# A change to a kernel

A Trainium2 kernel in raw Bass. Each change is traced through the code before it is run; then its result is given, and at the end why.

## The inputs

From the reference program:

~~~python
D_MODEL = 1024
BATCH = 1
SEQ = 512
DEPTH = 2
N_MIXERS = 2
D_FF = 2816
EPS = 1e-6
A_HEADS = 4
A_DK = 128
A_DV = 256
A_QK = A_HEADS * A_DK
A_V = A_HEADS * A_DV
A_CONV = 4
A_CHUNK = 64
A_PROJ = 2 * A_QK + 2 * A_V + 2 * A_HEADS
B_HEADS = 4
B_DH = 128
B_DV = 2 * B_DH
B_QK = B_HEADS * 2 * B_DH
B_V = B_HEADS * B_DV
B_PROJ = 2 * B_QK + B_V
ROPE_THETA = 500000.0
ROPE_DIM = B_DH // 4
Q_BLOCK = 128
N_A = (DEPTH + 1) // 2
N_B = DEPTH // 2
kernel_name = "hybrid_mlstm_diffattn_macaron_adaln"
_drawn_inputs = setup_inputs
def setup_inputs(seed: int = 0) -> dict:
    key = jax.random.key(seed)
    ks = jax.random.split(key, 24)
    f32 = jnp.float32
    def nrm(k, shape, scale):
        return jax.random.normal(k, shape, f32) * scale
    x = nrm(ks[0], (BATCH, SEQ, D_MODEL), 1.0)
    c = nrm(ks[1], (BATCH, D_MODEL), 1.0)
    offs = jax.random.randint(ks[2], (BATCH, 1), 0, 1024, dtype=jnp.int32)
    positions = (offs + jnp.arange(SEQ, dtype=jnp.int32)[None, :]).astype(jnp.int32)
    ada_w = nrm(ks[3], (DEPTH, D_MODEL, 9 * D_MODEL), 0.3 * D_MODEL ** -0.5)
    ada_base = jnp.zeros((DEPTH, 3, 3, D_MODEL), f32).at[:, :, 2, :].set(1.0)
    ada_b = (ada_base + nrm(ks[4], (DEPTH, 3, 3, D_MODEL), 0.02)).reshape(DEPTH, 9 * D_MODEL)
    norm_g = 1.0 + nrm(ks[5], (DEPTH, 3, D_MODEL), 0.02)
    ffn_w13 = nrm(ks[6], (DEPTH, 2, D_MODEL, 2 * D_FF), D_MODEL ** -0.5)
    ffn_w2 = nrm(ks[7], (DEPTH, 2, D_FF, D_MODEL), D_FF ** -0.5)
    a_w_in = nrm(ks[8], (N_A, D_MODEL, A_PROJ), D_MODEL ** -0.5)
    a_conv_w = nrm(ks[9], (N_A, A_CONV, 2 * A_QK), A_CONV ** -0.5)
    a_conv_b = nrm(ks[10], (N_A, 2 * A_QK), 0.02)
    i_bias = nrm(ks[11], (N_A, A_HEADS), 0.1)
    f_bias = jnp.linspace(3.0, 6.0, A_HEADS, dtype=f32)[None, :] + nrm(ks[12], (N_A, A_HEADS), 0.1)
    a_b_if = jnp.concatenate([i_bias, f_bias], axis=-1)
    a_norm_g = 1.0 + nrm(ks[13], (N_A, A_V), 0.02)
    a_w_out = nrm(ks[14], (N_A, A_V, D_MODEL), A_V ** -0.5)
    b_w_in = nrm(ks[15], (N_B, D_MODEL, B_PROJ), D_MODEL ** -0.5)
    b_lam = nrm(ks[16], (N_B, 4, B_DH), 0.1)
    b_norm_g = 1.0 + nrm(ks[17], (N_B, B_DV), 0.02)
    b_w_out = nrm(ks[18], (N_B, B_V, D_MODEL), B_V ** -0.5)
    final_g = 1.0 + nrm(ks[19], (D_MODEL,), 0.02)
    return {"x": x, "c": c, "positions": positions, "ada_w": ada_w, "ada_b": ada_b,
            "norm_g": norm_g, "ffn_w13": ffn_w13, "ffn_w2": ffn_w2,
            "a_w_in": a_w_in, "a_conv_w": a_conv_w, "a_conv_b": a_conv_b, "a_b_if": a_b_if,
            "a_norm_g": a_norm_g, "a_w_out": a_w_out,
            "b_w_in": b_w_in, "b_lam": b_lam, "b_norm_g": b_norm_g, "b_w_out": b_w_out,
            "final_g": final_g}
def setup_inputs(seed=0):
    import zlib
    import numpy as np
    out = dict(_drawn_inputs(seed))
    spreads = {}
    factors = {'a_conv_b': 8.0, 'a_norm_g': 12.773, 'b_norm_g': 23.937, 'final_g': 7.907}
    for name, (base, spread) in spreads.items():
        noise = np.random.default_rng([zlib.crc32(name.encode()), seed]).standard_normal(out[name].shape)
        drawn = base * np.exp(spread * noise) if base else spread * noise
        out[name] = __import__('jax').numpy.asarray(drawn.astype(out[name].dtype))
    for name, factor in factors.items():
        out[name] = (out[name] * factor).astype(out[name].dtype)
    return out
~~~

## The kernel

This version passes the check below. Parts that the changes do not touch are left out, as marked.

~~~python
import math
from contextlib import ExitStack
import numpy as np
import concourse.bass as bass
from concourse import mybir
F32 = mybir.dt.float32
F32R = mybir.dt.float32r
I32 = mybir.dt.int32
ALU = mybir.AluOpType
ACT = mybir.ActivationFunctionType
AX = mybir.AxisListType
P = 128
D = 1024
S = 512
FF = 2816
KT = D // P
FT = FF // P
ST = S // P
HEADS = 4
# ... lines 20 to 30 left out
SLOTS = 4
# ... lines 32 to 49 left out
T_A = more_uses(T_F0, *[N13 // 4] * 4)
T_A_OUT = more_uses(T_A, 10, 10, 10, 10)
# ... lines 52 to 58 left out
O_A = more_uses(O_F0, 5, 4)
O_A_OUT = more_uses(O_A, HEADS, HEADS)
# ... lines 61 to 71 left out
Q_A = Q_F0 + 2 * KT
Q_A_OUT = Q_A + 2 * KT
Q_F1 = Q_A_OUT + KT
Q_F2 = Q_F1 + 2 * KT
Q_B = Q_F2 + 2 * KT
Q_B_OUT = Q_B + 2 * KT
# ... lines 78 to 104 left out
def build_trunk(nc, xT, c_row, cols, gate_bias, rope_rows, positions, ada, w13, w2, wa, wb, out):
    ctx = ExitStack()
    with ctx:
        def sem(name):
            return ctx.enter_context(nc.semaphore(name))
        top = [(nc.sbuf_base + 63) // 64 * 64]
        def at(name, shape, dt, offset):
            return nc.alloc_sbuf_tensor_at(name, shape, dt, offset=offset)
# ... lines 113 to 117 left out
        h_hi = place("h_hi", [P, KT, S], F32R)
        h_lo = place("h_lo", [P, KT, S], F32R)
# ... lines 120 to 122 left out
        buf = [place(f"buf{i}", [P, S]) for i in range(2)]
# ... lines 124 to 126 left out
        ada_region = top[0]
        ada_raw = [place(f"ada_raw{i}", [P, 1024]) for i in range(2)]
        cond = place("cond", [P, D])
        region = top[0]
# ... lines 131 to 169 left out
        early_ada, x_sq = carve(
            [("early_ada", [P, EARLY * KT, 1024]), ("x_sq", [P, KT, S])],
            region, region_end)
        a_qk, a_v, a_o, a_h, neg_m, exp_m = carve(
            [("a_qk", [P, 8, S]), ("a_v", [P, ST, 1024]), ("a_o", [P, 8, S]), ("a_h", [P, 8, S]),
             ("neg_m", [P, HEADS, S]), ("exp_m", [P, HEADS, S])], region, region_end)
# ... lines 176 to 181 stand in the diff
             ("b_rot", [ROPE_DIM, S]), ("b_tmp", [ROPE_DIM, S])], region, region_end)
        b_at = (b_at0, b_at1)
        b_p0, b_p1, b_cos, b_sin = carve(
            [("b_p0", [P, 2, S]), ("b_p1", [P, 2, S]), ("b_cos", [ROPE_DIM, S]), ("b_sin", [ROPE_DIM, S])],
            ada_region, region)
        b_p = (b_p0, b_p1)
        trig_a, trig_b = carve([("trig_a", [ROPE_DIM, S]), ("trig_b", [ROPE_DIM, S])], ada_region, region)
        pos_i = at("pos_i", [ROPE_DIM, S], I32, ada_region + 4096)
        acc = ctx.enter_context(nc.psum_tensor("acc", [P, 4, S], F32))
        outp = ctx.enter_context(nc.psum_tensor("outp", [P, 2, S], F32))
        stat = ctx.enter_context(nc.psum_tensor("stat", [P, S], F32))
        aux = ctx.enter_context(nc.psum_tensor("aux", [P, S], F32))
# ... lines 194 to 196 left out
        unit_done = sem("unit_done")
# ... lines 198 to 209 left out
        act_hi_ready = sem("act_hi_ready")
        act_lo_ready = sem("act_lo_ready")
# ... lines 212 to 218 left out
        c_loaded = sem("c_loaded")
# ... lines 220 to 240 left out
        av_done = sem("av_done")
        den_read = sem("den_read")
# ... lines 243 to 247 left out
        a_std_ready = sem("a_std_ready")
        a_inv_ready = sem("a_inv_ready")
        a_inv_spread = sem("a_inv_spread")
        a_factor_ready = sem("a_factor_ready")
# ... lines 252 to 283 left out
        def _(sp):
# ... lines 285 to 346 left out
            sp.wait_ge(av_done, HEADS)
# ... lines 348 to 379 left out
        def _(pe):
            def three(bank, a_hi, a_lo, b_hi, b_lo, start, stop):
                pe.matmul(bank, a_hi, b_hi, start=start, stop=False)
                pe.matmul(bank, a_hi, b_lo, start=False, stop=False)
                return pe.matmul(bank, a_lo, b_hi, start=False, stop=stop)
            def block_of(s, n):
                return w_hi[s][:, n * P:(n + 1) * P], w_lo[s][:, n * P:(n + 1) * P]
# ... lines 387 to 389 left out
            def unit(base, more, bank):
                pe.wait_ge(lo_ready, base + more + 1)
                for k in range(KT):
                    last = three(bank, *block_of(base % SLOTS, k), h_hi[:, k, :], h_lo[:, k, :],
                                 k == 0, k == KT - 1)
                last.then_inc(unit_done, 1)
            def first_group(U, T, n):
                def product(s, k, half):
                    t = tok(half)
                    last = three(acc[:, s, t], *block_of((U + s) % SLOTS, k),
                                 h_hi[:, k, t], h_lo[:, k, t], k == 0, k == KT - 1)
                    if half == 1 and k == KT - 1:
                        last.then_inc(unit_done, 1)
                for half in range(2):
                    for k in range(KT):
                        pe.wait_ge(act_lo_ready, Q_IN[n] + 8 * half + k + 1)
                        for s in range(2):
                            if half == 0 and k == 0:
# ... lines 408 to 439 stand in the diff
                    u = U + m
                    s = u % SLOTS
                    pe.wait_ge(lo_ready, u + 1)
                    for tt in range(ST):
                        if m == 0:
                            take_acc(T, first + tt)
                        for k in (2 * m, 2 * m + 1):
                            last = v_product(acc[:, tt, :], tt, k, s)
                        if m == 3 and tt < ST - 1:
                            last.then_inc(v_tile_done, 1)
                    last.then_inc(unit_done, 1)
# ... lines 451 to 454 left out
            def norm_sum(n, half):
                r = n - 1
                pe.wait_ge(sq_added, ADD_BASE[r] + 1 + (KT if half == 0 else SQUARES[r]))
                for j in (2 * half, 2 * half + 1):
                    last = pe.matmul(stat[:, j:j + 1], sumsq[:, j * P:(j + 1) * P], ones[:, 0:1],
                                     start=True, stop=True)
                last.then_inc(stat_done, 1)
            def first_norm_sum(half):
                pe.wait_ge(sq_done, KT)
                for j in (2 * half, 2 * half + 1):
                    for k in range(KT):
                        last = pe.matmul(stat[:, j:j + 1], x_sq[:, k, j * P:(j + 1) * P], ones[:, 0:1],
                                         start=k == 0, stop=k == KT - 1)
                last.then_inc(stat_done, 1)
            def spread_rstd(n, half):
                pe.wait_ge(rstd_ready, 2 * n + half + 1)
                pe.matmul(rstd_bank(half), ones[:, :], rstd[:, tok(half)], start=True, stop=True)\
                  .then_inc(rstd_spread, 1)
            def ffn(p):
                U, T, W = U_FFN[p], T_FFN[p], U_FFN[p] + N13
# ... lines 475 to 479 left out
                def out_tile(j, bank, t, use, more=0, hold=False, between=lambda m: None):
                    pe.wait_ge(out_free[bank], O_FFN[p][bank] + 1 + use + more)
                    for m in range(4):
# ... lines 483 to 485 left out
                        for b in range(W2_SPLIT[m]):
                            kt = W2_START[m] + b
                            last = three(outp[:, bank, t], *block_of(base % SLOTS, b),
                                         g_hi[:, kt, t], g_lo[:, kt, t], kt == 0, kt == FT - 1)
                        if not hold:
                            last.then_inc(unit_done, 1)
                        elif m == 3:
                            last.then_inc(half_done, 1)
# ... lines 494 to 501 left out
                def norm_first_half(m):
                    if m == 0:
                        norm_sum(n, 0)
                    if m == 1:
                        spread_rstd(n, 0)
                out_tile(KT - 1, 0, tok(1), KT // 2, between=norm_first_half)
# ... lines 508 to 514 stand in the diff
                        if half and s < 6:
                            pe.wait_ge(out_free[s - 4], O[s - 4] + 1)
                            bank = outp[:, s - 4, t]
                        else:
                            take_acc(T, s + 4 * half)
                            bank = acc[:, s % 4, t]
                        pe.wait_ge(lo_ready, U + s + 1)
                        for k in range(KT):
                            if half and s == 4 and k == 5:
# ... lines 524 to 531 stand in the diff
                first_group(U, T, 1)
                for s in range(4, 8):
                    take_acc(T, s)
                    unit(U + s, 0, acc[:, s % 4, :])
                unit(U + 8, 0, aux[:, :])
# ... lines 537 to 544 left out
                def spread_row(row, first):
                    for h in range(HEADS):
                        take_acc(T, first + h)
                        pe.matmul(acc[:, h, :], select[:, h, :], rows[:, row, :], start=True, stop=True)\
                          .then_inc(spread_done, 1)
                def scores(h):
                    for j in range(ST):
# ... lines 552 to 563 stand in the diff
                        for d in range(2):
                            c0 = h * DV + d * P
                            last = pe.matmul(outp[:, d, j * P:S], a_v[:, j, c0:c0 + P], w,
                                             start=j == 0, stop=j == ST - 1)
                    last.then_inc(av_done, 1)
                def head_sum(h, bank):
                    pe.wait_ge(a_pair_ready, h + 1)
                    for j in range(ST):
                        last = pe.matmul(bank[:, ST * h + j:ST * h + j + 1],
                                         a_qk[:, h, j * P:(j + 1) * P], ones[:, 0:1], start=True, stop=True)
                    last.then_inc(a_ss_done, 1)
                def spread_inverse(h, bank):
                    pe.wait_ge(a_inv_ready, h + 1)
                    pe.matmul(bank, ones[:, :], neg_m[:, h, :], start=True, stop=True)\
                      .then_inc(a_inv_spread, 1)
                pe.wait_ge(m_rows_ready, 1)
                for j in range(ST):
                    last = pe.transpose(stat[:, 4 * j:4 * j + 4], rows[:, 2, j * P:(j + 1) * P],
                                        ident[0:HEADS, 0:HEADS])
                last.then_inc(u_turned, 1)
# ... lines 584 to 595 left out
                mix(1)
                o_tile(4)
                scores(3)
                o_tile(5)
                mix(2)
                take_acc(T, 40 + 2)
# ... lines 602 to 628 stand in the diff
                v_half(U + 4, T, 4)
                def chunk(c):
                    bank = acc[:, c % 2, :]
                    take_acc(T, 4 * (2 + c // 2) + c % 2)
                    if c < 12:
                        unit(U + 8 + c, 0, bank)
                        return
                    for k in range(KT):
                        u = U + 20 + k // 2
                        pe.wait_ge(lo_ready, u + 1)
                        last = v_product(bank, c - 12, k, u % SLOTS)
                        if c == 15 and k % 2:
                            last.then_inc(unit_done, 1)
                    if c < 15:
                        last.then_inc(v_part_done, 1)
# ... lines 644 to 652 left out
                def turn(n):
# ... lines 654 to 656 left out
                    for j in range(i + 1):
                        last = pe.transpose(outp[:, n % 2, j * P:(j + 1) * P],
                                            b_p[n % 2][:, 0, j * P:(j + 1) * P], ident[:, :])
                    last.then_inc(turned, 1)
                def mix(h):
# ... lines 662 to 670 left out
                    for d in range(2):
                        bank = head_bank(h, d)
                        c0 = h * DV + d * P
                        for j in range(ST):
                            last = pe.matmul(bank[:, j * P:S], b_v[:, j, c0:c0 + P],
                                             b_at[h % 2][:, j, j * P:S], start=j == 0, stop=j == ST - 1)
                    last.then_inc(pv_done, 1)
                def head_sum(h):
                    pe.wait_ge(b_pair_ready, h + 1)
                    for j in range(ST):
                        last = pe.matmul(stat[:, ST * h + j:ST * h + j + 1],
                                         b_qk[:, 2 * h, j * P:(j + 1) * P], ones[:, 0:1], start=True, stop=True)
                    last.then_inc(b_ss_done, 1)
                def spread_inverse(h):
                    pe.wait_ge(b_inv_ready, h + 1)
                    if h:
                        pe.wait_ge(b_factor_ready, h)
                    pe.matmul(aux[:, :], ones[:, :], b_qk[:, 8 + 2 * h, :], start=True, stop=True)\
                      .then_inc(b_inv_spread, 1)
# ... lines 690 to 703 stand in the diff
                for s in range(2):
                    for k in range(2):
                        out_product(U + 24, T_B_OUT, Q_B_OUT, s, k)
                turn(15)
                for s in range(2, 4):
                    for k in range(2):
                        out_product(U + 24, T_B_OUT, Q_B_OUT, s, k)
# ... lines 711 to 718 stand in the diff
            pe.matmul(aux[:, 0:2], ones[:, :], lam_mul[:, :], start=True, stop=True).then_inc(lam_sum_done, 1)
            pe.wait_ge(lam_exp_ready, 1)
            first_norm_sum(0)
            first_norm_sum(1)
            spread_rstd(0, 0)
# ... lines 724 to 729 left out
        @block.scalar
        def _(act):
            def high_part(base, more=0, n=1024):
                act.wait_ge(raw_loaded[base % RAWS], 16 * (base // RAWS + 1) + (16 // RAWS) * more)
                if base >= SLOTS:
# ... lines 735 to 744 stand in the diff
                ins.then_inc(act_hi_ready, 1)
            def root(n, half):
                act.wait_ge(stat_done, 2 * n + half + 1 if n else 2)
                act.activation(std_col[:, 2 * half:2 * half + 2], stat[:, 2 * half:2 * half + 2], ACT.Sqrt,
                               bias=eps[:, 0:1], scale=1.0 / D).then_inc(std_ready, 1)
# ... lines 750 to 776 left out
            def ffn(p):
                U, T, r = U_FFN[p], T_FFN[p], N_FFN[p]
                def step(i, more):
                    for j in range(2):
                        u, f = U + 4 * i + 2 * j, 2 * i + j
                        F = FT * p + f
                        act.wait_ge(unit_done, u + 1 + 4 * more)
# ... lines 784 to 789 left out
                        dst = g_hi[:, f, :] if isinstance(more, int) else \
                            g_hi[:, bass.ds(2 * more + f, 1), :].rearrange("p a s -> p (a s)")
                        act.activation(dst, buf[j][:, :], ACT.Copy).then_inc(g_hi_ready, 1)
# ... lines 793 to 808 left out
                def last_tile(half):
                    bank = 1 - half
                    act.wait_ge(out_free[bank], O_FFN[p][bank] + 1 + KT // 2 + half)
# ... lines 812 to 818 left out
            def out_projection(U, T, O, r):
# ... lines 820 to 823 left out
                def last_tile(o, half):
                    if half and o < 6:
                        act.wait_ge(out_free[o - 4], O[o - 4] + 2)
# ... lines 827 to 832 left out
            def mixer_a():
                U, T = U_A, T_A
                for t in range(8):
                    high_part(U + t + 4)
                    read_out(act, T, t)
                    act.activation(a_qk[:, t, :], buf[t % 2][:, :], ACT.Silu).then_inc(a_qk_ready, 1)
# ... lines 839 to 842 left out
                act.activation(rows[:, 6, :], rows[:, 5, :], ACT.Ln, bias=1.0).then_inc(f_log_ready, 1)
# ... lines 844 to 847 left out
                def keep_rows(n, dst):
                    for h in range(HEADS):
                        act.wait_ge(spread_done, 4 * n + h + 1)
                        act.activation(dst[:, h, :], acc[:, h, :], ACT.Copy).then_inc(acc_free[h], 1)
                def o_gate(t):
                    act.wait_ge(unit_done, U + 17 + t + 1)
                    act.activation(a_o[:, t, :], stat[:, :], ACT.Tanh, scale=0.5).then_inc(a_o_ready, 1)
                def decays(h):
                    act.wait_ge(diag_ready, h + 1)
                    if h >= 2:
                        act.wait_ge(av_done, h - 1)
                    for j in range(ST):
                        u = u_col[:, 4 * j + h:4 * j + h + 1]
                        o = WT_OFF[j]
                        ins = act.activation(a_wt[h % 2][:, o:o + P], buf[h % 2][:, j * P:(j + 1) * P],
                                             ACT.Exp, bias=u)
                        if j < ST - 1:
                            ins = act.activation(a_wt[h % 2][:, o + P:o + S - j * P],
                                                 neg_m[:, h, (j + 1) * P:S], ACT.Exp, bias=u)
                    ins.then_inc(decay_ready, 1)
# ... lines 868 to 872 left out
                def head_root(h, n, bank):
                    act.wait_ge(a_ss_done, h + n)
                    cs = slice(ST * h, ST * (h + n))
                    act.activation(head_std[:, cs], bank[:, cs], ACT.Sqrt, bias=eps[:, 0:1], scale=1.0 / DV)\
                       .then_inc(a_std_ready, n)
                def keep_factor(h, bank):
                    act.wait_ge(a_inv_spread, h + 1)
                    act.activation(exp_m[:, h, :], bank, ACT.Copy).then_inc(a_factor_ready, 1)
                keep_rows(0, neg_m)
                decays(0)
                o_gate(0)
                high_part(U + 21)
                keep_rows(1, exp_m)
# ... lines 886 to 893 stand in the diff
                high_part(U + 24)
                decays(3)
                o_gate(4)
                high_part(U + 25)
                head_square(1)
                o_gate(5)
                high_part(U + 26)
                head_root(0, 2, acc[:, 2, :])
                head_square(2)
                o_gate(6)
# ... lines 904 to 923 stand in the diff
                for m in range(3):
                    high_part(U + m + 4)
                for tt in range(2):
                    act.wait_ge(v_tile_done, before + tt + 1)
                    act.activation(dst[:, tt, half * 512:half * 512 + 512], acc[:, tt, :], ACT.Copy)\
                       .then_inc(acc_free[tt], 1)
                high_part(U + 7)
            def mixer_b():
                U, T = U_B, T_B
                def keep_qk(t, bank):
                    act.activation(b_qk[:, QK_TILE[t], :], acc[:, bank, :], ACT.Copy,
                                   scale=DK ** -0.5 if QK_TILE[t] < 8 else 1.0).then_inc(acc_free[bank], 1)
# ... lines 936 to 938 left out
                for t in range(4):
                    act.wait_ge(unit_done, U + t + 1)
# ... lines 941 to 943 left out
                def keep_chunk(c):
                    if c < 12:
                        act.wait_ge(unit_done, U + 8 + c + 1)
# ... lines 947 to 951 left out
                    else:
                        act.wait_ge(unit_done, U + 24)
                    act.activation(b_v[:, c - 12, 512:1024], acc[:, c % 2, :], ACT.Copy)\
                       .then_inc(acc_free[c % 2], 1)
                def exps(n):
                    h, i = divmod(n, ST)
                    act.wait_ge(max_ready, n + 1)
                    if n >= 2:
                        act.wait_ge(turned, n - 1)
                        act.wait_ge(p_ready, n - 1)
                    for c in range(2):
                        act.activation(b_p[n % 2][:, c, 0:(i + 1) * P], acc[:, 2 + c, 0:(i + 1) * P], ACT.Exp,
                                       bias=neg_max[:, n % 2, c:c + 1], accum_out=row_sum[:, n % 2, c:c + 1])\
                           .then_inc(acc_free[2 + c], 1)
                def keep_turned(n):
                    h, i = divmod(n, ST)
                    act.wait_ge(turned, n + 1)
                    if h >= 2:
                        act.wait_ge(pv_done, h - 1)
                    act.activation(b_at[h % 2][:, 0:i + 1, i * P:(i + 1) * P],
                                   outp[:, n % 2, 0:(i + 1) * P].rearrange("p (j k) -> p j k", k=P), ACT.Copy)\
                       .then_inc(out_free[n % 2], 1)
# ... lines 974 to 977 left out
                def head_root(h):
                    act.wait_ge(b_ss_done, h + 1)
                    cs = slice(ST * h, ST * h + ST)
                    act.activation(head_std[:, cs], stat[:, cs], ACT.Sqrt, bias=eps[:, 0:1], scale=1.0 / DV)\
                       .then_inc(b_std_ready, 1)
                def keep_factor(h):
                    act.wait_ge(b_inv_spread, h + 1)
                    act.activation(b_qk[:, 9 + 2 * h, :], aux[:, :], ACT.Copy).then_inc(b_factor_ready, 1)
                for n in range(4 * HEADS):
                    keep_chunk(n)
                    if n in (8, 12):
                        head_root(n // 4 - 2)
# ... lines 990 to 1008 stand in the diff
                        head_root(2)
                    if k == 3:
                        keep_factor(2)
                        head_square(3)
                    if k == 4:
                        head_root(3)
# ... lines 1015 to 1026 left out
            act.activation(lam_exp[:, :], aux[:, 0:2], ACT.Exp).then_inc(lam_exp_ready, 1)
# ... lines 1028 to 1043 left out
        def _(dve):
            chain = [0]
            def link(ins):
                chain[0] += 1
                ins.then_inc(dve_step, 1)
# ... lines 1049 to 1051 left out
            def low_part(base, more=0, n=1024):
                dve.wait_ge(hi_ready, base + more + 1)
                s = base % SLOTS
                dve.tensor_tensor(w_lo[s][:, 0:n], raw[base % RAWS][:, 0:n],
                                  w_hi[s][:, 0:n].bitcast(F32), ALU.subtract).then_inc(lo_ready, 1)
            def lows(q, bias, make, t=slice(0, S)):
                def low(k):
                    dve.wait_ge(act_hi_ready, q + k + 1)
                    hi = h_hi[:, k, t].bitcast(F32)
                    if bias is None:
                        ins = dve.tensor_tensor(h_lo[:, k, t], buf[k % 2][:, t], hi, ALU.subtract)
                    else:
                        ins = dve.scalar_tensor_tensor(out=h_lo[:, k, t], in0=buf[k % 2][:, t],
                                                       scalar=bias[:, k:k + 1], in1=hi,
                                                       op0=ALU.add, op1=ALU.subtract)
                    ins.then_inc(act_lo_ready, 1)
                for k in range(KT + 1):
                    if k < KT:
                        if k >= 2:
                            dve.wait_ge(act_lo_ready, q + k - 1)
# ... lines 1072 to 1232 left out
            def out_projection(U, r):
                prepare_residual(r, 1.0)
                for o in range(4):
                    dve.wait_ge(unit_done, U + o + 1)
                    residual(r, o, o, acc[:, o % 4, :], acc_free[o % 4], unit=(U + o + 4,))
                for o in range(4, KT):
                    dve.wait_ge(half_done, HALVES[r] + o - 4 + 1)
                    residual(r, o, o, acc[:, o % 4, tok(0)], acc_free[o % 4], tok(0))
                def update(o):
                    dve.wait_ge(unit_done, U + o + 1)
                    bank, free = (outp, out_free) if o < 6 else (acc, acc_free)
                    take_residual(o, bank[:, o % 4, tok(1)], free[o % 4], tok(1))
                return update, lambda o: add_square(r, o + 4, tok(1))
            def v_evac(U, dst, half, before):
                for m in range(3):
                    low_part(U + m + 4)
                for tt in range(2, 4):
                    if tt == 2:
                        dve.wait_ge(v_tile_done, before + 3)
                    else:
                        dve.wait_ge(unit_done, U + 4)
# ... lines 1254 to 1256 left out
            def mixer_a():
                U, T = U_A, T_A
                for t in range(8):
                    dve.wait_ge(unit_done, U + t + 1)
# ... lines 1261 to 1271 left out
                    ins.then_inc(acc_free[t % 4], 1)
                    low_part(U + t + 4)
                dve.wait_ge(unit_done, U + 9)
                dve.wait_ge(small_loaded, 32)
                R = [rows[:, n, :] for n in range(8)]
                dve.tensor_scalar(R[0], aux[0:HEADS, :], gbias[:, 0:1], None, ALU.add).then_inc(dve_step, 1)
# ... lines 1278 to 1314 left out
                def heads_out(h):
                    dve.wait_ge(av_done, h + 1)
# ... lines 1317 to 1321 left out
                    dve.tensor_tensor(rstd[:, :], aux[:, :], rstd[:, :], ALU.max).then_inc(den_read, 1)
                    dve.wait_ge(den_read, h + 1)
# ... lines 1324 to 1327 left out
                def gated(t):
                    dve.wait_ge(a_o_ready, t + 1)
                    dve.scalar_tensor_tensor(out=a_o[:, t, :], in0=a_o[:, t, :], scalar=1.0,
                                             in1=a_h[:, t, :], op0=ALU.add, op1=ALU.mult)\
                       .then_inc(gated_ready, 1)
                def pair(h):
                    dve.wait_ge(a_sq_ready, h + 1)
                    dve.tensor_tensor(a_qk[:, h, :], a_qk[:, h, :], a_qk[:, 4 + h, :], ALU.add)\
                       .then_inc(a_pair_ready, 1)
                def inverse(h):
                    cs = slice(ST * h, ST * h + ST)
                    dve.wait_ge(a_std_ready, h + 1)
                    link(dve.reciprocal(head_inv[:, cs], head_std[:, cs]))
                    dve.tensor_tensor(neg_m[:, h, :].rearrange("p (j k) -> p j k", k=P),
                                      ident[:, :].unsqueeze(1).broadcast_to([P, ST, P]),
                                      head_inv[:, cs].unsqueeze(2).broadcast_to([P, ST, P]), ALU.mult)\
                       .then_inc(a_inv_ready, 1)
# ... lines 1345 to 1356 left out
                heads_out(1)
                low_part(U + 24)
                weights(3)
                low_part(U + 25)
                gated(0)
                gated(1)
                pair(0)
# ... lines 1364 to 1396 stand in the diff
                link(dve.tensor_copy(trig_a[:, :], pos_i[:, :]))
                link(dve.tensor_scalar(trig_a[:, :], trig_a[:, :], rope_row[:, 0:1], None, ALU.mult))
            def trig_reduce(step):
                A, B = trig_a[:, :], trig_b[:, :]
                rounder = 1.5 * 2.0 ** 23
                link(dve.tensor_scalar(B, A, 1.0 / (step * TWO_PI), rounder, ALU.mult, ALU.add))
                link(dve.tensor_scalar(B, B, rounder, None, ALU.subtract))
# ... lines 1404 to 1413 left out
            def mixer_b():
                U, T = U_B, T_B
# ... lines 1416 to 1437 left out
                def combine(n):
                    h, i = divmod(n, ST)
                    N = (i + 1) * P
                    inv, pr = row_inv[:, n % 2, :], b_p[n % 2]
                    for c in range(2):
                        read_out(dve, T, 4 * (2 + n) + 2 + c)
                    link(dve.reciprocal(inv, row_sum[:, n % 2, :]))
                    link(dve.tensor_tensor(inv[:, 1:2], inv[:, 1:2], neg_lam[:, :], ALU.mult))
                    link(dve.tensor_scalar(pr[:, 1, 0:N], pr[:, 1, 0:N], inv[:, 1:2], None, ALU.mult))
                    dve.scalar_tensor_tensor(out=pr[:, 0, 0:N], in0=pr[:, 0, 0:N], scalar=inv[:, 0:1],
                                             in1=pr[:, 1, 0:N], op0=ALU.mult, op1=ALU.add).then_inc(p_ready, 1)
# ... lines 1449 to 1454 left out
                def pair(h):
                    dve.wait_ge(b_sq_ready, h + 1)
                    dve.tensor_tensor(b_qk[:, 2 * h, :], b_qk[:, 2 * h, :], b_qk[:, 2 * h + 1, :], ALU.add)\
                       .then_inc(b_pair_ready, 1)
                def inverse(h):
                    cs = slice(ST * h, ST * h + ST)
                    dve.wait_ge(b_std_ready, h + 1)
                    link(dve.reciprocal(head_inv[:, cs], head_std[:, cs]))
                    dve.tensor_tensor(b_qk[:, 8 + 2 * h, :].rearrange("p (j k) -> p j k", k=P),
                                      ident[:, :].unsqueeze(1).broadcast_to([P, ST, P]),
                                      head_inv[:, cs].unsqueeze(2).broadcast_to([P, ST, P]), ALU.mult)\
                       .then_inc(b_inv_ready, 1)
                def make(t):
                    h = t // 2
                    if t >= 2:
                        dve.wait_ge(act_lo_ready, Q_B_OUT + t - 1)
                    dve.wait_ge(b_factor_ready, h + 1)
                    dve.scalar_tensor_tensor(out=buf[t % 2][:, :], in0=b_o[:, t, :],
                                             scalar=bg_col[:, t % 2:t % 2 + 1], in1=b_qk[:, 9 + 2 * h, :],
                                             op0=ALU.mult, op1=ALU.mult).then_inc(src_ready, 1)
                def low(t):
                    dve.wait_ge(act_hi_ready, Q_B_OUT + t + 1)
                    dve.tensor_tensor(h_lo[:, t, :], buf[t % 2][:, :], h_hi[:, t, :].bitcast(F32), ALU.subtract)\
                       .then_inc(act_lo_ready, 1)
                for t in range(4):
                    low_part(U + t + 4)
                    rope(t)
                v_evac(U + 4, b_v, 0, 6)
                dve.wait_ge(lam_ready, 1)
                for n in range(4 * HEADS):
                    if n >= 1:
                        combine(n - 1)
# ... lines 1487 to 1513 stand in the diff
                low(2)
                inverse(2)
                low(3)
                keep(3)
                make(4)
                pair(3)
# ... lines 1520 to 1537 left out
            dve.tensor_scalar(neg_lam[:, :], neg_lam[:, :], LAM_INIT, None, ALU.subtract).then_inc(lam_ready, 1)
# ... lines 1539 to 1619 left out
~~~

## The check

Each version is built for the chip and then run in the instruction-level simulator with its race detector on. The run must end, and the outputs must be finite and agree with the reference within bounds. A version can fail by a data race, a semaphore race, a deadlock, NaN or inf, wrong values, a read of memory that it has not written, or a refusal by the build. The simulator fills memory that was never written with NaN and refuses most reads of bytes that still belong to an earlier tile.

## Change 1, to the kernel above

~~~diff
--- before.py
+++ after.py
@@ -176,6 +176,9 @@
         rows = at("rows", [HEADS, 8, S], F32, region + 3 * 16384)
         WT_OFF = (0, 512, 896, 1152)
         a_wt = carve([("a_wt0", [P, 1280]), ("a_wt1", [P, 1280])], ada_region, region)
+        y_home = (ada_region, region + 16384)
+        y_hi = [at(f"y_hi{i}", [P, S], F32R, y_home[i]) for i in range(2)]
+        y_lo = [at(f"y_lo{i}", [P, S], F32R, y_home[i] + 2048) for i in range(2)]
         b_qk, b_v, b_o, b_at0, b_at1, b_rot, b_tmp = carve(
             [("b_qk", [P, 16, S]), ("b_v", [P, ST, 1024]), ("b_o", [P, 8, S]),
              ("b_at0", [P, ST, S]), ("b_at1", [P, ST, S]),
@@ -408,32 +411,30 @@
                                 pe.wait_ge(lo_ready, U + s + 1)
                                 take_acc(T, s)
                             product(s, k, half)
-                    if half == 0 and n:
-                        norm_sum(n, 1)
                     for s in range(2, 4):
                         if half == 0:
                             pe.wait_ge(lo_ready, U + s + 1)
                             take_acc(T, s)
                         for k in range(KT):
                             product(s, k, half)
-                        if half == 0 and s == 2:
-                            spread_rstd(n, 1)
-            def out_product(U, T, q, s, k):
+                            if half == 0 and n and s == 2 and k == 3:
+                                norm_sum(n, 1)
+                            if half == 0 and s == 3 and k == 1:
+                                spread_rstd(n, 1)
+            def out_product(U, T, q, s, k, early=()):
                 pe.wait_ge(act_lo_ready, q + k + 1)
                 if k == 0:
                     pe.wait_ge(lo_ready, U + s + 1)
                     take_acc(T, s)
-                last = three(acc[:, s, :], *block_of((U + s) % SLOTS, k),
-                             h_hi[:, k, :], h_lo[:, k, :], k == 0, k == KT - 1)
+                y = early[k] if k < len(early) else (h_hi[:, k, :], h_lo[:, k, :])
+                last = three(acc[:, s, :], *block_of((U + s) % SLOTS, k), *y, k == 0, k == KT - 1)
                 if k == KT - 1:
                     last.then_inc(unit_done, 1)
-            def out_first_group(U, T, q, before, free_banks=None, first=0):
+            def out_first_group(U, T, q, before, first):
                 for s, k in [(s, k) for k in range(first, KT - 2) for s in range(4)] + \
                             [(s, k) for s in range(4) for k in range(KT - 2, KT)]:
-                    if s == 0 and k in before:
-                        before[k]()
-                    if k == 0 and free_banks:
-                        free_banks(s)
+                    if (k, s) in before:
+                        before[k, s]()
                     out_product(U, T, q, s, k)
             def v_half(U, T, first):
                 for m in range(4):
@@ -508,7 +509,7 @@
                 if p == 3:
                     norm_sum(n, 1)
                     spread_rstd(n, 1)
-            def out_projection(U, T, O, n):
+            def out_projection(U, T, O, n, early=()):
                 for half in range(2):
                     t = tok(half)
                     for s in range(4, 8):
@@ -524,8 +525,8 @@
                                 norm_sum(n, 0)
                             if half and s == 5 and k == 2:
                                 spread_rstd(n, 0)
-                            last = three(bank, *block_of((U + s) % SLOTS, k),
-                                         h_hi[:, k, t], h_lo[:, k, t], k == 0, k == KT - 1)
+                            y = [y[:, t] for y in early[k]] if k < len(early) else (h_hi[:, k, t], h_lo[:, k, t])
+                            last = three(bank, *block_of((U + s) % SLOTS, k), *y, k == 0, k == KT - 1)
                         last.then_inc(unit_done if half else half_done, 1)
             def mixer_a():
                 U, T = U_A, T_A
@@ -552,12 +553,14 @@
                         take_acc(T, 24 + 4 * h + j)
                         pe.matmul(acc[:, j, 0:S - j * P], a_qk[:, 4 + h, j * P:(j + 1) * P],
                                   a_qk[:, h, j * P:S], start=True, stop=True).then_inc(st_done, 1)
-                def mix(h):
+                def mix(h, between=()):
                     pe.wait_ge(out_free[0], O_A[0] + h + 1)
                     pe.wait_ge(out_free[1], O_A[1] + h + 1)
                     if h:
                         pe.wait_ge(den_read, h)
                     for j in range(ST):
+                        if j in between:
+                            between[j]()
                         read_out(pe, T, 24 + 4 * h + j)
                         w = a_wt[h % 2][:, WT_OFF[j]:WT_OFF[j] + S - j * P]
                         pe.matmul(aux[:, j * P:S], ones[:, :], w, start=j == 0, stop=j == ST - 1)
@@ -602,27 +605,32 @@
                 head_sum(0, acc[:, 2, :])
                 head_sum(1, acc[:, 2, :])
                 o_tile(6)
-                mix(3)
-                for h in range(2):
+                def early_factor(h):
                     take_acc(T, 40 + h)
                     spread_inverse(h, acc[:, h, :])
+                mix(3, {1: lambda: early_factor(0), 2: lambda: early_factor(1)})
                 o_tile(7)
+                pe.wait_ge(den_read, 4)
+                head_sum(2, aux)
                 pe.wait_ge(a_std_ready, 2)
-                head_sum(2, acc[:, 2, :])
-                def third_factor():
-                    spread_inverse(2, aux[:, :])
+                early = [(y_hi[k][:, :], y_lo[k][:, :]) for k in range(2)]
+                for k in range(2):
+                    for s in range(3):
+                        if k == 0 and s < 2:
+                            pe.wait_ge(a_factor_ready, s + 1)
+                        out_product(U + 25, T_A_OUT, Q_A_OUT, s, k, early)
+                for k in range(2):
+                    out_product(U + 25, T_A_OUT, Q_A_OUT, 3, k, early)
+                def last_sum():
                     pe.wait_ge(a_o_ready, 8)
                     head_sum(3, stat)
-                def fourth_factor():
+                def last_factor():
                     pe.wait_ge(a_factor_ready, 3)
                     spread_inverse(3, aux[:, :])
-                def free_banks(s):
-                    if s < 2:
-                        pe.wait_ge(a_factor_ready, s + 1)
-                    if s == 2:
-                        pe.wait_ge(a_std_ready, 3)
-                out_first_group(U + 25, T_A_OUT, Q_A_OUT, {2: third_factor, 4: fourth_factor}, free_banks)
-                out_projection(U + 25, T_A_OUT, O_A_OUT, 2)
+                out_first_group(U + 25, T_A_OUT, Q_A_OUT,
+                                {(2, 2): lambda: spread_inverse(2, aux[:, :]), (3, 0): last_sum, (4, 0): last_factor},
+                                first=2)
+                out_projection(U + 25, T_A_OUT, O_A_OUT, 2, early)
             def mixer_b():
                 U, T = U_B, T_B
                 first_group(U, T, 4)
@@ -690,14 +698,14 @@
                 chunk(0)
                 for n in range(4 * HEADS):
                     scores(n)
+                    if n in (8, 12):
+                        head_sum(n // 4 - 2)
                     if n + 1 < 4 * HEADS:
                         chunk(n + 1)
                     if n >= 1:
                         turn(n - 1)
                     if n in (5, 9):
                         mix(n // 4 - 1)
-                    if n in (7, 11):
-                        head_sum(n // 4 - 1)
                     if n in (8, 12):
                         spread_inverse(n // 4 - 2)
                 mix(2)
@@ -711,8 +719,8 @@
                 head_sum(2)
                 mix(3)
                 out_first_group(U + 24, T_B_OUT, Q_B_OUT,
-                                {2: lambda: spread_inverse(2), 3: lambda: head_sum(3), 4: lambda: spread_inverse(3)},
-                                first=2)
+                                {(2, 0): lambda: spread_inverse(2), (3, 0): lambda: head_sum(3),
+                                 (4, 0): lambda: spread_inverse(3)}, first=2)
                 out_projection(U + 24, T_B_OUT, O_B_OUT, 5)
             pe.wait_ge(pool_consts, 6)
             pe.wait_ge(lam_mul_ready, 1)
@@ -735,10 +743,10 @@
                     act.wait_ge(unit_done, base + more - SLOTS + 1)
                 act.activation(w_hi[base % SLOTS][:, 0:n], raw[base % RAWS][:, 0:n], ACT.Copy)\
                    .then_inc(hi_ready, 1)
-            def split_high(q, k, t=slice(0, S), bias=None):
+            def split_high(q, k, t=slice(0, S), bias=None, dst=None):
                 act.wait_ge(src_ready, q + 1)
                 if bias is None:
-                    ins = act.activation(h_hi[:, k, t], buf[k % 2][:, t], ACT.Copy)
+                    ins = act.activation(h_hi[:, k, t] if dst is None else dst, buf[k % 2][:, t], ACT.Copy)
                 else:
                     ins = act.activation(h_hi[:, k, t], buf[k % 2][:, t], ACT.Identity,
                                          bias=bias[:, k:k + 1])
@@ -886,8 +894,8 @@
                 decays(1)
                 o_gate(1)
                 high_part(U + 22)
+                o_gate(2)
                 decays(2)
-                o_gate(2)
                 high_part(U + 23)
                 head_square(0)
                 o_gate(3)
@@ -904,20 +912,20 @@
                 high_part(U + 27)
                 keep_factor(0, acc[:, 0, :])
                 keep_factor(1, acc[:, 1, :])
+                split_high(Q_A_OUT, 0, dst=y_hi[0][:, :])
+                act.wait_ge(av_done, 4)
+                split_high(Q_A_OUT + 1, 1, dst=y_hi[1][:, :])
+                high_part(U + 28)
                 o_gate(7)
-                act.preload_act_table(ACT.Sqrt)
-                for k in range(KT):
+                head_root(2, 1, aux)
+                for k in range(2, KT):
                     split_high(Q_A_OUT + k, k)
-                    if k == 0:
-                        high_part(U + 28)
-                        head_root(2, 1, acc[:, 2, :])
-                    if k == 1:
+                    if k == 2:
                         head_square(3)
-                    if k == 2:
+                    if k == 3:
                         keep_factor(2, aux[:, :])
-                    if k == 3:
+                    if k == 4:
                         head_root(3, 1, stat)
-                    if k == 4:
                         keep_factor(3, aux[:, :])
                 return out_projection(U + 25, T_A_OUT, O_A_OUT, 1)
             def v_evac(U, dst, half, before):
@@ -990,19 +998,21 @@
                     if n in (9, 13):
                         keep_factor(n // 4 - 2)
                     if n == 15:
+                        split_high(Q_B_OUT + 1, 1)
+                        high_part(U + 26)
+                    exps(n)
+                    if n == 14:
                         high_part(U + 24)
+                        high_part(U + 25)
+                        act.wait_ge(unit_done, U + 24)
                         split_high(Q_B_OUT, 0)
-                        high_part(U + 25)
-                    exps(n)
                     if n >= 1:
                         keep_turned(n - 1)
                     if n in (6, 10):
                         head_square(n // 4 - 1)
-                split_high(Q_B_OUT + 1, 1)
-                high_part(U + 26)
                 high_part(U + 27)
+                keep_turned(15)
                 head_square(2)
-                keep_turned(15)
                 for k in range(2, KT):
                     split_high(Q_B_OUT + k, k)
                     if k == 2:
@@ -1364,33 +1374,51 @@
                 pair(1)
                 low_part(U + 26)
                 heads_out(2)
+                inverse(0)
+                inverse(1)
                 gated(2)
                 gated(3)
-                inverse(0)
-                inverse(1)
                 pair(2)
                 low_part(U + 27)
-                gated(4)
-                gated(5)
-                heads_out(3)
                 def make(t):
                     h = t // 2
-                    if t == 2:
-                        low_part(U + 28)
-                        inverse(2)
-                    if t == 3:
-                        pair(3)
-                    if t == 4:
-                        gated(6)
-                    if t == 5:
-                        gated(7)
-                        inverse(3)
+                    if t >= 2:
+                        dve.wait_ge(act_lo_ready, Q_A_OUT + t - 1)
                     dve.wait_ge(a_factor_ready, h + 1)
                     dve.wait_ge(gated_ready, t + 1)
                     dve.scalar_tensor_tensor(out=buf[t % 2][:, :], in0=a_o[:, t, :],
                                              scalar=ag_col[:, t:t + 1], in1=exp_m[:, h, :],
                                              op0=ALU.mult, op1=ALU.mult).then_inc(src_ready, 1)
-                lows(Q_A_OUT, None, make)
+                def low(t):
+                    lo, hi = (y_lo[t][:, :], y_hi[t][:, :]) if t < 2 else (h_lo[:, t, :], h_hi[:, t, :])
+                    dve.wait_ge(act_hi_ready, Q_A_OUT + t + 1)
+                    dve.tensor_tensor(lo, buf[t % 2][:, :], hi.bitcast(F32), ALU.subtract)\
+                       .then_inc(act_lo_ready, 1)
+                make(0)
+                make(1)
+                gated(4)
+                low(0)
+                gated(5)
+                heads_out(3)
+                low(1)
+                low_part(U + 28)
+                make(2)
+                make(3)
+                inverse(2)
+                low(2)
+                pair(3)
+                low(3)
+                gated(6)
+                make(4)
+                gated(7)
+                make(5)
+                low(4)
+                inverse(3)
+                low(5)
+                make(6)
+                make(7)
+                low(6)
+                low(7)
                 return out_projection(U + 25, 1)
             def trig_angles():
                 dve.wait_ge(pos_loaded, 16)
@@ -1487,27 +1515,27 @@
                     if n == 15:
                         make(0)
                         low_part(U + 24)
+                        make(1)
+                        low(0)
+                        low_part(U + 25)
                     maxima(n)
                     if n in (8, 12):
                         inverse(n // 4 - 2)
                     if n == 11:
                         low_part(U + 12 + n)
-                    if n in (7, 11):
-                        pair(n // 4 - 1)
                     if n < 12:
                         rope(4 + n)
                     if n < 11:
                         low_part(U + 12 + n)
+                    if n in (7, 11):
+                        pair(n // 4 - 1)
                     if n in (6, 10):
                         keep(n // 4 - 1)
-                make(1)
-                low(0)
-                low_part(U + 25)
-                combine(15)
                 low(1)
                 low_part(U + 26)
+                combine(15)
+                low_part(U + 27)
                 keep(2)
-                low_part(U + 27)
                 pair(2)
                 make(2)
                 make(3)
~~~

### Trace

1. Hunks in order.
- y_hi/y_lo: two F32R pairs of 2048 bytes per tensor, at `ada_region` and `region + 16384`.
- first_group: `norm_sum(n, 1)` moves to s=2,k=3 and `spread_rstd(n, 1)` to s=3,k=1 of half 0.
- out_product/out_first_group: `early` operands, and hooks keyed (k, s).
- out_projection: `early` on PE.
- mix: hooks per j.
- PE mixer A tail: factors 0 and 1 inside mix(3), head_sum(2) into aux, out products k=0,1 first.
- PE mixer B: head_sum at n=8,12, hook keys.
- ACT: `dst`, o_gate(2) before decays(2), new tail for A, new order at n=14,15 for B.
- DVE: lows replaced by explicit make/low for A; make(1), low(0), low_part(U+25) pulled into n=15 for B; pair and keep moved.

2. Whose bytes are y's? a_wt0 is 1280*4 = 5120 bytes at `ada_region`, so y_hi[0] (0..2048) and y_lo[0] (2048..4096) lie in it. Its last reader is mix(2), which brings av_done to 3. ACT writes y_hi[0] before its own `act.wait_ge(av_done, 4)`. Is that a race? split_high waits src_ready from make(0). DVE issues make(0) after heads_out(2), whose first line is `dve.wait_ge(av_done, h + 1)` = 3. PE to DVE to ACT is a semaphore chain, so it closes. y_lo[0] is written by DVE after the same wait.

3. a_qk takes 8*512*4 = 16384 bytes, so y[1] covers a_v[:, 0, :], 4096 bytes. ACT waits av_done 4 before y_hi[1]. DVE writes y_lo[1] in low(1) after heads_out(3), which waits for 4. Both close.

4. Later tenants of `ada_region`: pos_i starts at +4096, exactly where y_lo[0] ends. SP's `sp.wait_ge(av_done, HEADS)` precedes left-out transfers. cond starts at +8192 and a_wt1 ends at 10240, so mixer A has already overwritten cond. trig_a and trig_b do cover y[0], and the call of trig_angles is left out. A call after the residual updates, which wait unit_done, would be ordered. No printed line places it earlier.

5. Reads of y: out_product waits act_lo_ready q+1 and q+2, raised by low(0) and low(1). Each low waits act_hi_ready, so both halves are written. out_projection slices `y[:, t]`, a 256-token half if tok halves S. The dtype is F32R like h_hi, and `hi.bitcast(F32)` serves DVE.

6. Does h_hi get overwritten under o_tile(7)? The first h_hi write is split_high k=2, after o_gate(7), which waits unit_done U+25. h_lo[:, 2] waits act_hi_ready from that split. Closed.

7. mix(3) hooks. j=0 reads out use 36. At j=1, take_acc(T, 40) needs bank 0 freed, as read_out of use 36 already required. spread_inverse(0) waits a_inv_ready 1: inverse(0) follows heads_out(2), which needs only av_done 3. It also needs a_std_ready, from head_root(0, 2), fed by the sums issued before mix(3). inverse(1) is next. DVE's weights(3) comes earlier. No cycle. The aux and outp groups stay open meanwhile, but the factors go to acc banks 0 and 1. By the Trainium skill's page on PSUM, a first matmul clears bits only in its own bank, so those groups survive.

8. Banks of the early products: s=0 and s=1 wait a_factor_ready 1 and 2 (ACT has read banks 0 and 1). s=2 follows `pe.wait_ge(a_std_ready, 2)`, the reader of bank 2. Bank 3 has take_acc only, and no use 43 is printed. head_sum(2, aux) follows den_read 4, so DVE has read aux. Columns 8..11 match head_root's cs. spread_inverse(2) overwrites aux only after a_inv_ready 3, itself after head_root(2). The fourth waits a_factor_ready 3. stat waits a_o_ready 8.

9. Cycle test on the A tail.
- ACT: keep_factor 0 and 1, split 0, av_done 4, split 1, high 28, o_gate 7, root 2, split 2, square 3, split 3, keep 2, split 4, root 3, keep 3, split 5.
- DVE: make 0 and 1, low 0, heads_out 3, low 1, low_part 28, make 2 and 3, inverse 2, low 2, pair 3, low 3, make 4 and 5, low 4, inverse 3, low 5.
- low 0 needs split 0, which needs both factors from PE's mix(3); that holds. s=3 needs lo_ready U+29, raised after low 1, and low 1 needs split 1. make(2) needs act_lo Q+1, met.
- make(4) needs factor 3: keep 2 needs PE at (2,2), which needs inverse 2 and low 2. Met.
- root 3 needs last_sum at (3,0), from pair 3. inverse 3 needs root 3, which comes after split 4. keep 3 needs PE at (4,0), after low 3. low 5 needs split 5, after keep 3. Closed.

10. Does buf survive? make(1)'s buf[1] lives across heads_out(3). Its printed lines use rstd and aux; some are left out. make(t) waits act_lo_ready Q+t-1, so buf[t%2] has been consumed by low(t-2). Eight makes and eight lows keep the counts. gated(4) and gated(5) use head 2's tiles, already written.

11. o_gate(2) before decays(2): could PE's o_tile(2) need decays(2)? On PE only mix(2) reads its result, and the printed order puts mix(2) after o_tile(5). Scores reuse banks released by earlier heads. high_part(U+23) still follows o_gate(2). It closes as far as printed.

12. first_group: spread_rstd(n, 1) now sits behind lo_ready U+4 and take_acc(T, 3). Could DVE make low_part(U+3) only after waiting for the second-half rstd? take_acc itself is safe for n = 2 and 5, since the norm sum needed the same tile 7 residual. The lo_ready part stays open, with no printed line against it.

13. Mixer B, n=8: PE runs scores(8), head_sum(0), chunk(9), turn(7), spread_inverse(0). ACT's head_root(0) before exps(8) needs only scores(8), freed by exps(7), and pair(0) from DVE n=7. inverse(0) follows maxima(8). n=12 is the same with index 1.

14. n=14 and 15. ACT after exps(14) waits unit_done U+24, raised by chunk(15), which PE issues in n=14 after scores(14); its bank 1 was freed by keep_chunk(13). split_high(Q, 0) waits make(0) in DVE n=15, behind combine(14), which needs exps(14), already issued. low(0) needs split 0; maxima(15) needs scores(15), which needs exps(14) and turn(13), fed by combine(13). ACT then does split 1 from make(1), and exps(15) from maxima(15). h_hi is free, since chunk(15) is done. No cycle.

15. B tail: PE runs mix(2), products s=0,1, turn(15), products s=2,3, head_sum(2). combine(15) and low_part(27) come before keep(2), so turn(15) and s=3 do not need it. keep_turned(15) before head_square(2) waits only on turn(15). pair(2) then follows. Hook keys (2,0), (3,0), (4,0) equal the old points.

16. Removing preload_act_table costs at most time: the Trainium skill's ScalarE page says the back end puts a table load before each activation that needs one.

17. The riskiest new access is ACT's write of y_hi[0] over a_wt0; heads_out(2)'s av_done wait ahead of make(0) closes it. What remains is a possible hang from the later spread_rstd and the unseen place of trig_angles. Every traced chain closes, so the forecast is a pass.

Verdict before the run: it passes the check (chance of passing: 77 in 100).

### Result

The version passed the check. It also gave the right result on a Trainium2 chip.

## Why change 1 passed

A near version failed with a data race:

~~~text
RaceCondition: Single-core race (core 0)
READ(y_lo1_114) without proper synchronization with prior op WRITE(cond_69) that updates c_loaded to 32, but this READ only waited on c_loaded >= 16. The prior op is SDMA packets on HWDGE queue of SP (qSPDynamicHW) engines 0,1,2,3,4,5,6,7,8,9,10,11,12,13,14,15 (#165 on engine 0).
Prior Instruction I-452 :  SP DMACopy wait:S[av_done]>=4 out=[dt.float32@cond_69_set:[[1024, 128], [1, 1024]]] in=[dt.float32@c_row_set:[[0, 128], [1, 1024]]] queue=qSPDynamicHW mode=Copy oob_is_err=True cce_op=AluOpType.bypass single_packet=False ant_dge_precooked=True  update:S[c_loaded]+=16
[cut]
~~~

From that version to this one:

~~~diff
--- before.py
+++ after.py
@@ -177,6 +177,7 @@
         WT_OFF = (0, 512, 896, 1152)
         a_wt = carve([("a_wt0", [P, 1280]), ("a_wt1", [P, 1280])], ada_region, region)
-        y_hi = [at(f"y_hi{i}", [P, S], F32R, ada_region + 5120 * i) for i in range(2)]
-        y_lo = [at(f"y_lo{i}", [P, S], F32R, ada_region + 5120 * i + 2048) for i in range(2)]
+        y_home = (ada_region, region + 16384)
+        y_hi = [at(f"y_hi{i}", [P, S], F32R, y_home[i]) for i in range(2)]
+        y_lo = [at(f"y_lo{i}", [P, S], F32R, y_home[i] + 2048) for i in range(2)]
         b_qk, b_v, b_o, b_at0, b_at1, b_rot, b_tmp = carve(
             [("b_qk", [P, 16, S]), ("b_v", [P, ST, 1024]), ("b_o", [P, 8, S]),
~~~

The easiest place to break is the home of the early y tiles, since a new use of `ada_region` begins after av_done reaches 4. SP's `DMACopy` into `cond` carries a wait for that count. `ada_raw` takes 8192 bytes, so `cond` covers offsets 8192 to 12288.

In the near version `y_lo[1]` sat at 5120 + 2048 = 7168 and ran to 9216, so it shared 1024 bytes with `cond`. Its tile is also written and read after av_done 4, and nothing ordered the reads in PE's `out_projection` with the reload. The message names that pair: I-452 writing `cond_69` and a READ of `y_lo1_114`. The reader is not named; likely PE's `out_projection`, which reads `early` again.

Here `y_home = (ada_region, region + 16384)` puts pair 1 over `a_v[:, 0, :]`, since `a_qk` fills 16384 bytes. `act.wait_ge(av_done, 4)` and `heads_out(3)` place both writes after the last printed reads of `a_v`. Pair 0 ends at 4096, below `pos_i` and `cond`; its own writes follow av_done 3, the last use of `a_wt0`.

The trace in hindsight. The forecast was right. Steps 3 and 4 decided it: pair 1 lies in `a_v`, pair 0 ends at 4096 and `cond` starts at 8192. Step 4 did not identify the `cond` reload that the message shows, and step 17 ranked the `a_wt0` reuse above it.

Step 15 is false: keep_turned(15) "waits only on turn(15)". With h = 3 the code also has `act.wait_ge(pv_done, h - 1)`, a count of 2, met by mix(1) at n = 9.

Steps 4, 7, 10, 11 and 12 leaned on left-out lines. The pass settles for this build the doubts over `trig_angles` and the later `spread_rstd`; the chip run gave the right result. Later loads into `ada_raw[0]`, which shares bytes with pair 0, were never examined.

To carry over. When a new tile is placed over a retired buffer, list every later DMA and tile whose byte range meets it, and where accesses of different engines share bytes and one of them writes, require a wait between them (between compute instructions of one engine other than PE, a wait or an explicit drain); two accesses that both start after the same semaphore count are not ordered with each other by that count.
